# A change to a kernel

A Trainium2 kernel in Tile. Each change is traced through the code before it is run; then its result is given, and at the end why.

## The inputs

From the reference program:

~~~python
D_MODEL = 2048
BATCH = 1
SEQ = 256
DEPTH = 1
DEC_BATCH = 8
DEC_SEQ = 1
PAST_LEN = 256
PAGE_SIZE = 128
W_A = 2048
N_A_GROUPS = 8
A_GROUP = W_A // N_A_GROUPS
CHUNK = 128
W_B = 2048
N_B_BLOCKS = 16
B_BLOCK = W_B // N_B_BLOCKS
CONV_W = 4
C_RG = 8.0
N_HEADS = 16
HEAD_DIM = 128
N_KV = 4
N_IDX_HEADS = 16
IDX_DIM = 64
TOPK_MAX = 256
QBLOCK = 128
N_BRANCH = 3
EPS = 1e-6
SPLIT_SIZES = (W_A, W_A, W_A, W_B, W_B, N_HEADS * HEAD_DIM, N_KV * HEAD_DIM, N_KV * HEAD_DIM, N_IDX_HEADS * IDX_DIM, IDX_DIM, N_IDX_HEADS, N_HEADS * HEAD_DIM, N_BRANCH * D_MODEL)
N_IN = sum(SPLIT_SIZES)
kernel_name = 'hybrid_gmlp_rglru_dsa_decode_step'
_drawn_inputs = setup_inputs
def setup_inputs(seed: int = 0) -> dict:
    kit = iter(jax.random.split(jax.random.key(seed), 40))
    f32 = jnp.float32
    def nrm(shape, s=1.0):
        return jax.random.normal(next(kit), shape, f32) * s
    n_pages = PAST_LEN // PAGE_SIZE
    n_phys = (DEC_BATCH * n_pages * 5) // 4
    a_c = jax.random.uniform(next(kit), (DEPTH, W_B), f32, 0.9, 0.999)
    p = a_c ** (1.0 / C_RG)
    perm = jax.random.permutation(next(kit), n_phys)
    return {
        'x_prompt': nrm((BATCH, SEQ, D_MODEL)),
        'x_sample': nrm((DEC_BATCH, DEC_SEQ, D_MODEL)),
        'c_prompt': nrm((BATCH, D_MODEL)),
        'c_sample': nrm((DEC_BATCH, D_MODEL)),
        'cache_k': nrm((DEPTH, n_phys, PAGE_SIZE, N_KV, HEAD_DIM)),
        'cache_v': nrm((DEPTH, n_phys, PAGE_SIZE, N_KV, HEAD_DIM)),
        'cache_kidx': nrm((DEPTH, n_phys, PAGE_SIZE, IDX_DIM)),
        'state_conv': nrm((DEPTH, DEC_BATCH, CONV_W - 1, W_B)),
        'state_h': nrm((DEPTH, DEC_BATCH, W_B), 0.5),
        'page_table': perm[:DEC_BATCH * n_pages].reshape(DEC_BATCH, n_pages).astype(jnp.int32),
        'w_mod': nrm((DEPTH, D_MODEL, 3 * D_MODEL), 0.5 * D_MODEL ** -0.5),
        'b_mod': nrm((DEPTH, 3 * D_MODEL), 0.01),
        'g_pre': 1.0 + nrm((DEPTH, D_MODEL), 0.02),
        'w_in': nrm((DEPTH, D_MODEL, N_IN), D_MODEL ** -0.5),
        'g_v': 1.0 + nrm((DEPTH, W_A), 0.02),
        'w_s': nrm((DEPTH, N_A_GROUPS, CHUNK, CHUNK), CHUNK ** -0.5),
        'b_s': nrm((DEPTH, N_A_GROUPS, CHUNK), 0.01),
        'w_conv': nrm((DEPTH, CONV_W, W_B), CONV_W ** -0.5),
        'b_conv': nrm((DEPTH, W_B), 0.01),
        'w_rg_a': nrm((DEPTH, N_B_BLOCKS, B_BLOCK, B_BLOCK), B_BLOCK ** -0.5),
        'b_rg_a': nrm((DEPTH, W_B), 0.01),
        'w_rg_x': nrm((DEPTH, N_B_BLOCKS, B_BLOCK, B_BLOCK), B_BLOCK ** -0.5),
        'b_rg_x': nrm((DEPTH, W_B), 0.01),
        'lam': jnp.log(p) - jnp.log1p(-p),
        'w_pa': nrm((DEPTH, W_A, D_MODEL), W_A ** -0.5),
        'w_pb': nrm((DEPTH, W_B, D_MODEL), W_B ** -0.5),
        'w_pc': nrm((DEPTH, N_HEADS * HEAD_DIM, D_MODEL), (N_HEADS * HEAD_DIM) ** -0.5),
        'w_out': nrm((DEPTH, D_MODEL, D_MODEL), D_MODEL ** -0.5),
        'g_post': 1.0 + nrm((DEPTH, D_MODEL), 0.02),
    }
def setup_inputs(seed=0):
    import zlib
    import numpy as np
    out = dict(_drawn_inputs(seed))
    spreads = {}
    factors = {'g_pre': 2.709,
     'g_v': 7.583,
     'b_s': 8.0,
     'b_rg_a': 37.181,
     'b_rg_x': 26.454,
     'g_post': 23.345,
     'b_conv': 3.097}
    for name, (base, spread) in spreads.items():
        noise = np.random.default_rng([zlib.crc32(name.encode()), seed]).standard_normal(out[name].shape)
        drawn = base * np.exp(spread * noise) if base else spread * noise
        out[name] = jnp.asarray(drawn.astype(out[name].dtype))
    for name, factor in factors.items():
        out[name] = (out[name] * factor).astype(out[name].dtype)
    return out
~~~

## The kernel

This version passes the check below.

~~~python
from collections import defaultdict
from contextlib import ExitStack
import concourse.bass as bass
import concourse.tile as tile
from concourse import mybir
from concourse._compat import with_exitstack
F32 = mybir.dt.float32
F32R = mybir.dt.float32r
I32 = mybir.dt.int32
AF = mybir.ActivationFunctionType
OP = mybir.AluOpType
PSUM = bass.MemoryType.PSUM
P = 128
D = 2048
KB = D // P
NP = 256
NS = 8
T = NP + NS
PAGES = 2
N_PHYS = 20
KEYS = 257
EPS = 1e-6
FILL = -3.0e38
TAKEN = -3.4e38
MASKED = -1.0e30
TOPK = 64
SCALE = 128.0 ** -0.5
U, VA, ZA, XB, ZB, Q, K, V, QI, KI, WI, ZC, GM = (
    0, 2048, 4096, 6144, 8192, 10240, 12288, 12800, 13312, 14336, 14400, 14416, 16464)
ORDER = [("ki", 0)]
ORDER += [("k", j) for j in range(4)] + [("v", j) for j in range(4)] + [("qi", j) for j in range(8)]
ORDER += [("va", j) for j in range(KB)] + [("q", j) for j in range(KB)] + [("zc", j) for j in range(KB)]
ORDER += [x for j in range(KB) for x in (("g2", j), ("pc", j))]
ORDER += [x for j in range(KB) for x in (("u", j), ("za", j))]
ORDER += [x for j in range(KB) for x in (("g0", j), ("pa", j))]
ORDER += [x for j in range(KB) for x in (("xb", j), ("zb", j), ("g1", j - 1)) if x[1] >= 0]
ORDER += [("g1", KB - 1)] + [("pb", j) for j in range(KB)] + [("out", j) for j in range(KB)]
EARLY = 32
PIECES = [(0, 1), (1, 1), (2, 2), (4, 4), (8, 4), (12, 4)]
FOLLOW = [[(0, 0, 1), (8, 0, 1), (16, 0, 1)],
          [(0, 1, 1), (24, 0, 2), (8, 1, 1), (28, 0, 2), (16, 1, 1)]]
FOLLOW += [[(j, k0, nk) for j in range(0, EARLY, 8 // nk)] for k0, nk in PIECES[2:]]
GATES = [(0, 8), (8, 8)]
NRAW = 6
AHEAD = 2
NEAR = 60
CUT = 2
MOD_BY = 22
BATCH = [1, 2, 2, 4, 4, 4, 4, 4]
def _mods():
    out, off = [], 0
    for width in [256 * nk for _, nk in PIECES] + [128 * nk for _, nk in GATES]:
        per = max(1, 1024 // width)
        out.append([])
        for k in range(0, KB, per):
            out[-1].append((width, list(range(k, k + per)), off))
            off += width * per * P
    return out
MODS = _mods()
def _stream():
    items, n = [("m", 0, i) for i in range(len(MODS[0]))], 0
    for q, units in enumerate(FOLLOW):
        ms = [("m", q + 1, i) for i in range(len(MODS[q + 1]))] if q + 1 < len(PIECES) else []
        done = 0
        for x, (j, k0, nk) in enumerate(units):
            while done < len(ms) and (x == 2 if q == 0 else done * MOD_BY * len(units) <= x * EARLY * len(ms)):
                items.append(ms[done])
                done += 1
            items.append(("w", n, [(t, k0, nk) for t in range(j, j + 8 // nk)]))
            n += 1
        assert done == len(ms)
    gate = [("m", q, i) for q in range(len(PIECES), len(MODS)) for i in range(len(MODS[q]))]
    units = 0
    for j in range(EARLY, len(ORDER)):
        for k0 in (0, 8):
            items.append(("w", n, [(j, k0, 8)]))
            n += 1
            if gate and ORDER[j][0] in ("u", "za", "g0", "pa"):
                if units % 16 in (2, 4, 6, 8):
                    items.append(gate.pop(0))
                units += 1
    assert not gate
    return items
STREAM = _stream()
C_GPRE, C_GV, C_GPOST, C_BMOD, C_BCONV, C_WCONV, C_BA, C_BX, C_LAM, C_SH, C_SC, C_END = (
    0, 16, 32, 48, 96, 112, 176, 192, 208, 224, 352, 736)
class Tasks:
    def __init__(self):
        self.at = defaultdict(list)
        self.now = 0
    def spawn(self, gen, delay=1):
        self.at[self.now + delay].append(gen)
    def run(self):
        for gen in self.at.pop(self.now, []):
            d = next(gen, None)
            if d is not None:
                self.at[self.now + d].append(gen)
        self.now += 1
    def drain(self):
        while self.at:
            self.run()
@with_exitstack
def trunk_kernel(ctx: ExitStack, tc: tile.TileContext, a: dict, o: dict):
    nc = tc.nc
    act, dve, pool, pe, sp = nc.scalar, nc.vector, nc.gpsimd, nc.tensor, nc.sync
    const = ctx.enter_context(tc.tile_pool(name="const", bufs=1))
    big = ctx.enter_context(tc.tile_pool(name="big", bufs=6))
    wpool = ctx.enter_context(tc.tile_pool(name="wpool", bufs=1))
    work = ctx.enter_context(tc.tile_pool(name="work", bufs=1))
    ps = ctx.enter_context(tc.tile_pool(name="ps", bufs=1, space=PSUM))
    phase = ExitStack()
    ctx.enter_context(tc.manual_schedule())
    def slot(name, dt=F32, shape=(P, KB, T)):
        return big.tile(list(shape), dt, name=name, tag="big")
    def w(name, n=T, dt=F32):
        return work.tile([P, n], dt, name=name, tag="w", bufs=12)
    def acc(name):
        return ps.tile([P, 512], F32, name=name, tag="acc", bufs=3)
    def pss(name):
        return ps.tile([P, 512], F32, name=name, tag="s", bufs=3)
    def pst(name):
        return ps.tile([P, 512], F32, name=name, tag="t", bufs=2)
    copy = lambda out, x, scale=1.0: act.activation(out, x, AF.Copy, scale=scale)
    mul = lambda out, x, y: dve.tensor_tensor(out, x, y, OP.mult)
    add = lambda out, x, y: dve.tensor_tensor(out, x, y, OP.add)
    sub = lambda out, x, y: dve.tensor_tensor(out, x, y, OP.subtract)
    stt = lambda out, x, s, y, p, q: dve.scalar_tensor_tensor(out, x, s, y, op0=p, op1=q)
    f32 = lambda x: x.bitcast(F32)
    ct = const.tile([P, KB, 9], F32, name="ct")
    sp.dma_start(ct.rearrange("p k r -> p (k r)"), a["cT"])
    par = const.tile([P, C_END], F32, name="par")
    cpad = const.tile([P, KB, 32], F32, name="cpad")
    pool.memset(cpad, 0.0)
    ones = const.tile([P, P], F32, name="ones")
    dve.memset(ones, 1.0)
    warm = pst("warm")
    for _ in range(40):
        pe.matmul(warm[:, 0:P], ones, ones, start=True, stop=True)
    jp = w("jp", P, I32)
    pool.iota(jp, pattern=[[1, P]], base=0, channel_multiplier=-1)
    ident = const.tile([P, P], F32, name="ident")
    dve.tensor_scalar(ident, jp, 0.0, None, op0=OP.is_equal)
    def prm(c, k, n=1):
        return par[:, c + k:c + k + n]
    mA = const.tile([P, KB, 9], F32, name="mA")
    mB = const.tile([P, KB, 9], F32, name="mB")
    mG = const.tile([P, KB, 9], F32, name="mG")
    bsc1 = const.tile([P, KB], F32, name="bsc1")
    hb = const.tile([P, 2 * KB], F32, name="hb")
    sqacc = const.tile([P, T], F32, name="sqacc")
    vsr = const.tile([P, KB, NS], F32, name="vsr")
    rowc = const.tile([P, 16], F32, name="rowc")
    xs = const.tile([P, KB, NS], F32, name="xs")
    st = par[:, C_SC:C_END].rearrange("p (k j b) -> p k j b", k=KB, j=3)
    h0 = par[:, C_SH:C_SC].rearrange("p (k b) -> p k b", k=KB)
    tch = w("tch")
    ctf = ct.rearrange("p k r -> p (k r)")
    act.activation(tch[:, :KB * 9], ctf, AF.Tanh, scale=0.5)
    stt(ctf, tch[:, :KB * 9], 1.0, ctf, OP.add, OP.mult)
    dve.tensor_scalar(cpad[:, :, 0:9], ct, 0.5, None, op0=OP.mult)
    cp = phase.enter_context(tc.tile_pool(name="attn", bufs=1))
    def ctile(name, shape, dt=F32, bufs=1):
        return cp.tile(list(shape), dt, name=name, tag=name, bufs=bufs)
    pti = ctile("pti", [P, 16], I32)
    sli = ctile("sli", [NS, 32], I32)
    pool.iota(sli.rearrange("p (c s h) -> p c s h", c=4, s=2), pattern=[[-2, 4], [-1, 2], [0, 4]], base=0,
              channel_multiplier=1)
    sel = ctile("sel", [NS, 4, 32])
    dve.memset(sel, 0.0)
    dve.tensor_scalar(sel[:, :, 0:8], sli.rearrange("p (c x) -> p c x", c=4), 0.0, None, op0=OP.is_equal)
    rep = ctile("rep", [16, NS, 16])
    dve.tensor_copy(rep, ident[0:16, None, 0:16].to_broadcast([16, NS, 16]))
    blk = ctile("blk", [P, NS])
    dve.memset(blk, 1.0)
    pool.affine_select(blk, blk, [[-16, NS]], OP.is_ge, 0.0, base=0, channel_multiplier=1)
    pool.affine_select(blk, blk, [[16, NS]], OP.is_ge, 0.0, base=15, channel_multiplier=-1)
    qipad = ctile("qipad", [P, 4, 64])
    pool.memset(qipad, 0.0)
    qpad = [ctile(f"qpad{i}", [P, 4, 64]) for i in range(2)]
    ppad = [ctile(f"ppad{i}", [P, PAGES, 4, 64]) for i in range(2)]
    for x in (*qpad, *ppad):
        pool.memset(x, 0.0)
    items = STREAM
    m0 = len(MODS[0])
    RAW = {}
    S = {}
    rawx = slot("rawx", shape=(P, 4, 8 * P))
    free = {"w": [wpool.tile([P, 8 * P], F32, name=f"raw{n}") for n in range(NRAW)],
            "m": [wpool.tile([P, 8 * P], F32, name=f"rawm{n}") for n in range(4)]}
    extra = [rawx[:, n, :] for n in range(4)]
    free["m"] += extra
    lent = max(i for i, it in enumerate(items) if it[0] == "m" and it[1] < len(PIECES))
    ahead = {x: [i for i, it in enumerate(items) if it[0] == x] for x in "wm"}
    resting, units = [], [0]
    def next_load(now):
        while resting and resting[0][0] < now:
            r = resting.pop(0)[1]
            if ahead["m"] and (ahead["m"][0] <= lent or not any(r is x for x in extra)):
                free["m"].append(r)
        if ahead["m"] and ahead["m"][0] > lent:
            free["m"] = [x for x in free["m"] if not any(x is y for y in extra)]
        return min((ahead[x][0] for x in "wm" if ahead[x] and free[x]), default=None)
    def load(i):
        it = items[i]
        ahead[it[0]].pop(0)
        r = RAW[i] = free[it[0]].pop(0)
        if it[0] == "m":
            width, ks, off = MODS[it[1]][it[2]]
            n = width * len(ks)
            sp.dma_start(r[:, :n], bass.AP(tensor=a["wmod"].tensor, offset=off, ap=[[n, P], [1, n]]))
        else:
            sp.dma_start(r, a["wall"][it[1]])
    def used(i):
        r = RAW.pop(i)
        if items[i][0] == "m":
            resting.append((units[0], r))
        else:
            free["w"].append(r)
        return r
    NEAR = 60
    SPLIT = {}
    n_split = [0]
    todo = []
    def split_plan(n=AHEAD):
        if ahead["w"] and ahead["w"][0] <= NEAR:
            n = min(n, 1)
        while len(SPLIT) <= n:
            i = n_split[0]
            if i < len(items) and items[i][0] == "m":
                n_split[0] += 1
                continue
            if i not in RAW:
                return
            n_split[0] += 1
            wh = wpool.tile([P, 8 * P], F32R, name="wh", tag="wh", bufs=AHEAD + 1)
            wl = wpool.tile([P, 8 * P], F32R, name="wl", tag="wl", bufs=AHEAD + 1)
            SPLIT[i] = (wh, wl)
            m = 8 * P // CUT
            todo.extend((i, wh, wl, slice(c, c + m)) for c in range(0, 8 * P, m))
    def split_high(n=0):
        i, wh, _, c = todo[n]
        copy(wh[:, c], RAW[i][:, c])
    def split_low():
        i, wh, wl, c = todo.pop(0)
        sub(wl[:, c], RAW[i][:, c], f32(wh[:, c]))
        if c.stop == 8 * P:
            used(i)
    def split_some(n=None):
        for _ in range(len(todo) if n is None else min(n, len(todo))):
            split_high()
            split_low()
    def rstd(out, x, more=None):
        n = out.shape[1]
        v, t = w("nv")[:, 0:n], w("nt")[:, 0:n]
        dve.tensor_scalar(v, x, 1.0 / D, EPS, op0=OP.mult, op1=OP.add)
        if more is not None:
            stt(v, more, 1.0 / D, v, OP.mult, OP.add)
        act.activation(out, v, AF.Sqrt)
        dve.reciprocal(out, out)
        mul(t, out, out)
        stt(t, t, -0.5, v, OP.mult, OP.mult)
        stt(out, t, 1.5, out, OP.add, OP.mult)
    def rstd_rows(sums):
        p = pss("rsP")
        for c, lo in enumerate((0, P, T - P)):
            for i, x in enumerate(sums):
                pe.matmul(p[:, c:c + 1], x[:, lo:lo + P], ones[:, 0:1], start=i == 0, stop=i == len(sums) - 1,
                          skip_group_check=True)
        r, dg = w("rr")[:, 0:3], w("dg")
        rstd(r, p[:, 0:3])
        dve.tensor_scalar(dg[:, 0:P], ident, r[:, 0:1], None, op0=OP.mult)
        dve.tensor_scalar(dg[:, P:NP], ident, r[:, 1:2], None, op0=OP.mult)
        dve.tensor_scalar(dg[:, NP:T], ident[:, P - NS:P], r[:, 2:3], None, op0=OP.mult)
        yield
        p = pss("rbP")
        pe.matmul(p[:, 0:T], ones, dg, start=True, stop=True)
        yield p[:, 0:T]
    xr = slot("xr")
    for i in range(4):
        sp.dma_start(xr[:, 4 * i:4 * i + 4, :], a["xT"][:, 4 * i:4 * i + 4, :])
    while (i := next_load(0)) is not None:
        load(i)
        if i == 1:
            sp.dma_start(par[:, 0:C_SH], a["par"][:, 0:C_SH])
    sp.dma_start(par[:, C_SH:C_END], a["par"][:, C_SH:C_END])
    sp.dma_start(pti, bass.AP(tensor=a["pt"].tensor, offset=0, ap=[[0, P], [1, 16]]))
    act.activation(w("warm")[:, 0:1], ones[:, 0:1], AF.Sqrt)
    sums = [sqacc, w("sqacc2")]
    for k in range(KB):
        s = w("xsq")
        act.activation(sums[k] if k < 2 else s, xr[:, k, :], AF.Square)
        if k > 1:
            add(sums[k % 2], sums[k % 2], s)
    def norm_x():
        add(sqacc, sums[0], sums[1])
        rows = rstd_rows([sqacc])
        next(rows)
        yield
        S["r"] = next(rows)
        yield
        copy(sqacc, S["r"])
        S["r"] = sqacc
    norm = norm_x()
    pool.tensor_copy(xs, xr[:, :, NP:T])
    dve.tensor_scalar(bsc1, prm(C_BMOD, KB, KB), 1.0, None, op0=OP.add)
    dve.tensor_scalar(hb, prm(C_BA, 0, 2 * KB), 0.5, None, op0=OP.mult)
    hh = slot("hh", F32R)
    hl = slot("hl", F32R)
    part = [slot("part0"), slot("part1")]
    tasks = Tasks()
    MOD = {}
    held = []
    done_h = set()
    def groups_of(q):
        width = MODS[q][0][0]
        groups = min(4, width // P)
        return groups, width // groups
    def mod_products(q, m, r):
        width, ks, _ = MODS[q][m]
        groups, n = groups_of(q)
        if m == 0:
            MOD[q] = pst("pmod")
        for x, k in enumerate(ks):
            for g in range(groups):
                c = x * width + g * n
                pe.matmul(MOD[q][32 * g:32 * g + 32, 0:n], cpad[:, k, :], r[:, c:c + n],
                          start=k == 0, stop=k == KB - 1, skip_group_check=True)
    def mod_item(i):
        _, q, m = items[i]
        held.append(i)
        if len(held) < BATCH[q]:
            return
        for x in held:
            mod_products(q, items[x][2], used(x))
        held.clear()
        if m == len(MODS[q]) - 1:
            if q == 0:
                piece = mod_piece(q)
                next(piece)
                next(norm)
                split_plan(0)
                split_high(0)
                for _ in piece:
                    pass
                for n in range(1, CUT):
                    split_high(n)
                for n in range(CUT):
                    split_low()
                next(norm, None)
            elif q < len(PIECES):
                tasks.spawn(mod_piece(q), 0)
                if q == len(PIECES) - 1:
                    tasks.spawn(gather_kix(), 0)
            else:
                tasks.spawn(mod_gate(q - len(PIECES)), 1)
    def mod_turn(q, ms):
        groups, n = groups_of(q)
        r = 32 * groups
        pt = pss("modT")
        for b in range(n // P):
            pe.transpose(pt[:, b * P:b * P + r], ms[0:r, b * P:(b + 1) * P], ident[0:r, 0:r])
        return pt[:, 0:n].rearrange("p (b g r) -> p b g r", b=n // P, g=4)
    def mod_rows(q):
        groups, n = groups_of(q)
        ms = w("ms")
        copy(ms[0:32 * groups, 0:n], MOD.pop(q)[0:32 * groups, 0:n])
        return ms
    def by_k(x, g):
        return x.rearrange("p (g b) r -> p b g r", g=g)
    def by_k1(x, g):
        b = x.shape[1] // g
        return x.rearrange("p (g b) -> p b g", g=g)[:, :, :, None].to_broadcast([P, b, g, 9])
    def mod_piece(q):
        k0, nk = PIECES[q]
        ms = mod_rows(q)
        yield 1
        pt = mod_turn(q, ms)
        ks = slice(k0, k0 + nk)
        g = groups_of(q)[0] // 2
        add(by_k(mB[:, ks, :], g), pt[:, :, 0:g, 0:9], by_k1(prm(C_BMOD, k0, nk), g))
        add(by_k(mA[:, ks, :], g), pt[:, :, g:2 * g, 0:9], by_k1(bsc1[:, ks], g))
        mul(mA[:, ks, :], mA[:, ks, :], prm(C_GPRE, k0, nk)[:, :, None].to_broadcast([P, nk, 9]))
        r = S["r"]
        ts, samples = {}, w("hsm")[:, 0:nk * NS].rearrange("p (k b) -> p k b", k=nk)
        for k in range(k0, k0 + nk + 1):
            if k < k0 + nk:
                t = ts[k] = w("h_")
                stt(t[:, 0:NP], xr[:, k, 0:NP], mA[:, k, 0:1], r[:, 0:NP], OP.mult, OP.mult)
                act.activation(hh[:, k, 0:NP], t[:, 0:NP], AF.Identity, bias=mB[:, k, 0:1])
                if k == k0:
                    mul(samples, xr[:, ks, NP:T], mA[:, ks, 1:9])
                    mul(samples, samples, r[:, None, NP:T].to_broadcast([P, nk, NS]))
                    add(samples, samples, mB[:, ks, 1:9])
                    copy(hh[:, ks, NP:T], samples)
            if k > k0:
                stt(hl[:, k - 1, 0:NP], ts[k - 1][:, 0:NP], mB[:, k - 1, 0:1], f32(hh[:, k - 1, 0:NP]), OP.add,
                    OP.subtract)
                if k == k0 + 1:
                    sub(hl[:, ks, NP:T], samples, f32(hh[:, ks, NP:T]))
                done_h.add(k - 1)
            yield 1
    def mod_gate(q):
        k0, nk = GATES[q]
        ms = mod_rows(len(PIECES) + q)
        yield 1
        pt = mod_turn(len(PIECES) + q, ms)
        ks = slice(k0, k0 + nk)
        add(by_k(mG[:, ks, :], 4), pt[:, :, :, 0:9], by_k1(prm(C_BMOD, 2 * KB + k0, nk), 4))
        mul(mG[:, ks, :], mG[:, ks, :], prm(C_GPOST, k0, nk)[:, :, None].to_broadcast([P, nk, 9]))
    def gather_kix():
        S["pages"] = nc.values_load_multi_w_load_instructions(
            pti[0:1, :], engines=[mybir.EngineType.SP], min_val=0, max_val=N_PHYS - 1,
            skip_runtime_bounds_check_because="a page table holds pages of the caches")[1]
        kix = S["kix"] = slot("kix", shape=(P, NS, KEYS))
        for i in range(NS * PAGES):
            b, g = divmod(i, PAGES)
            sp.dma_start(kix[:, b, g * P:(g + 1) * P], a["cidx"][bass.ds(S["pages"][i] * P, P), :])
            yield 1
    kT = ctile("kT", [P, 4, T])
    vn = ctile("vn", [P, 2, 512])
    vsb = ctile("vsb", [P, 512])
    wiT = ctile("wiT", [16, T])
    kiT = ctile("kiT", [P, T])
    wn = ctile("wn", [P, 2, 16])
    wsel = ctile("wsel", [P, NS])
    score = ctile("score", [P, 384])
    bias = ctile("bias", [P, 384])
    rs = ctile("rs", [P, 2 * KEYS])
    ss, biasr = rs[0:NS, 0:KEYS], rs[:, KEYS:2 * KEYS]
    vs8 = rs[0:NS, 0:512]
    kih, kil = (ctile(name, [P, NP], F32R) for name in ("kih", "kil"))
    def at(name, n=384, bufs=4):
        return cp.tile([P, n], F32, name=name, tag="at", bufs=bufs)
    def post_ki(j, src):
        copy(wiT, src[0:16])
        copy(kiT[64:P, :], src[64:P])
        sp.dma_start(kiT[0:64, :], kiT[64:P, :])
        act.dma_start(o["ki"], kiT[64:P, :])
        pool.tensor_copy(S["kix"][64:P, :, 256], kiT[64:P, NP:T])
        yield 1
        p = pst("wiP")
        for c in range(2):
            pe.transpose(p[:, c * 16:c * 16 + 16], wiT[:, c * P:(c + 1) * P], ident[0:16, 0:16])
        pe.matmul(p[:, 32:32 + NS], rep.rearrange("p b h -> p (b h)"), wiT[:, NP:T], start=True, stop=True,
                  skip_group_check=True)
        dve.tensor_scalar(wn.rearrange("p c h -> p (c h)"), p[:, 0:32], 1.0 / 32, None, op0=OP.mult)
        stt(wsel, p[:, 32:32 + NS], 1.0 / 32, blk, OP.mult, OP.mult)
        yield 2
        copy(kih, kiT[:, 0:NP])
        sub(kil, kiT[:, 0:NP], f32(kih))
        pool.tensor_copy(S["kix"][0:64, :, 256], kiT[0:64, NP:T])
    def post_k(j, src):
        copy(kT[:, j, :], src)
        if j == 3:
            act.dma_start(o["k"], kT)
        return
        yield
    def post_v(j, src):
        vt = w("vt")
        copy(vt, src)
        act.dma_start(o["v"][j], vt)
        yield 1
        p = pst("vP")
        for c in range(2):
            pe.transpose(p[:, c * P:(c + 1) * P], vt[:, c * P:(c + 1) * P], ident)
        pe.transpose(p[0:NS, 256:384], vt[:, NP:T], ident)
        dve.tensor_copy(vn[:, :, j * P:(j + 1) * P], p[:, 0:256].rearrange("p (c d) -> p c d", c=2))
        dve.tensor_copy(vs8[:, j * P:(j + 1) * P], p[0:NS, 256:384])
        if j == 3:
            yield 2
            p = pst("vsP")
            pe.matmul(p, sel.rearrange("b c r -> b (c r)"), vs8, start=True, stop=True)
            copy(vsb, p)
    def post_qi(j, src):
        qs = src[:, NP:T].rearrange("p (c s) -> p c s", c=4)
        for e in range(2):
            for s in range(2):
                pool.tensor_copy(qipad[64 * e:64 * e + 64, :, 48 * s + 2 * j + e],
                                 qs[64 * e:64 * e + 64, :, s])
        qq = [w("qq", n=NP, dt=F32R) for _ in range(2)]
        for e in range(2):
            h, g = slice(64 * e, 64 * e + 64), slice(64 - 64 * e, P - 64 * e)
            copy(qq[e][h], src[h, 0:NP])
            pool.tensor_tensor(qq[e][g], src[h, 0:NP], f32(qq[e][h]), OP.subtract)
        yield 2
        lg = [pss("lgP") for _ in range(2)]
        for e in range(2):
            for lo, hi in ((0, P), (P, NP)):
                for x in (kih, kil):
                    pe.matmul(lg[e][:, lo:lo + hi], qq[e][:, lo:hi], x[:, 0:hi], start=x is kih, stop=x is kil,
                              skip_group_check=True)
        for e in range(2):
            r = at("relu")
            act.activation(r, lg[e][:, 0:384], AF.Relu)
            hd = 2 * j + e
            for c, (lo, hi) in enumerate(((0, P), (P, 384))):
                if hd == 0:
                    dve.tensor_scalar(score[:, lo:hi], r[:, lo:hi], wn[:, c, 0:1], None, op0=OP.mult)
                else:
                    stt(score[:, lo:hi], r[:, lo:hi], wn[:, c, hd:hd + 1], score[:, lo:hi], OP.mult, OP.add)
        if j == 7:
            tasks.spawn(top_k(), 1)
    def causal(x, fill):
        pool.affine_select(x[:, 0:P], x[:, 0:P], [[-1, P]], OP.is_ge, fill, base=0, channel_multiplier=1)
        pool.affine_select(x[:, P:384], x[:, P:384], [[-1, NP]], OP.is_ge, fill, base=P, channel_multiplier=1)
    def top_k():
        causal(score, FILL)
        p = pss("slP")
        for s in range(2):
            for c in range(4):
                b = 2 * c + s
                pe.matmul(p[32 * c:32 * c + 32, 0:KEYS], qipad[:, c, 32 * s:32 * s + 32], S["kix"][:, b, :],
                          start=s == 0, stop=s == 1, skip_group_check=True)
        sr = at("srelu")
        act.activation(sr[:, 0:KEYS], p[:, 0:KEYS], AF.Relu)
        yield 1
        p = pst("ssP")
        pe.matmul(p[0:NS, 0:KEYS], wsel, sr[:, 0:KEYS], start=True, stop=True)
        copy(ss, p[0:NS, 0:KEYS])
        mx = [ctile(f"mx{i}", [P, 8]) for i in range(3)]
        for r in range(TOPK // 8):
            for i, x in enumerate((score[:, P:384], score[:, 0:P])):
                dve.max(mx[i], x)
                dve.match_replace(x, mx[i], x, TAKEN)
            yield 2
        dve.tensor_scalar(bias, score, -3.35e38, MASKED, op0=OP.is_gt, op1=OP.mult)
        causal(bias, MASKED)
        S["gkv"] = [slot(f"gkv{i}", shape=(P, NS, 2, 2, P)) for i in range(2)]
        tasks.spawn(gather(0), 1)
        yield 1
        for r in range(TOPK // 8):
            dve.max(mx[2][0:NS], ss)
            dve.match_replace(ss, mx[2][0:NS], ss, TAKEN)
            if r % 2:
                yield 1
        yield 2
        dve.tensor_scalar(ss, ss, -3.35e38, MASKED, op0=OP.is_gt, op1=OP.mult)
        yield 1
        p = pst("brP")
        pe.matmul(p[:, 0:KEYS], sel.rearrange("b c r -> b (c r)"), ss, start=True, stop=True)
        copy(biasr, p[:, 0:KEYS])
    def post_va(j, src):
        if j == 0:
            S["vA"] = slot("vA", shape=(P, 2, D))
        g = w("ga")
        act.activation(g, src, AF.Gelu_apprx_tanh)
        s = w("gsq")
        act.activation(s, g, AF.Square)
        if j == 0:
            pool.tensor_copy(sqacc, s)
        else:
            pool.tensor_tensor(sqacc, sqacc, s, OP.add)
        pool.tensor_copy(vsr[:, j, :], g[:, NP:T])
        yield 2
        p = pst("vaP")
        for c in range(2):
            pe.transpose(p[:, c * P:(c + 1) * P], g[:, c * P:(c + 1) * P], ident)
        copy(S["vA"][:, :, j * P:(j + 1) * P], p[:, 0:256].rearrange("p (c d) -> p c d", c=2))
        if j == KB - 1:
            yield 56
            p = pst("vnP")
            for c in range(2):
                pe.matmul(p[:, c:c + 1], sqacc[:, c * P:(c + 1) * P], ones[:, 0:1], start=True, stop=True,
                          skip_group_check=True)
            pe.matmul(p[:, 2:2 + NS], ones, sqacc[:, NP:T], start=True, stop=True, skip_group_check=True)
            r = const.tile([P, 10], F32, name="vrs")
            rstd(r, p[:, 0:10])
            for c in range(2):
                yield 1
                dve.tensor_scalar(S["vA"][:, c, :], S["vA"][:, c, :], r[:, c:c + 1], None, op0=OP.mult)
            yield 1
            mul(vsr, vsr, r[:, None, 2:10].to_broadcast([P, KB, NS]))
            mul(vsr, vsr, prm(C_GV, 0, KB)[:, :, None].to_broadcast([P, KB, NS]))
            sp.dma_start(o["gv"], vsr)
    def post_q(h, src):
        n, hh4 = divmod(h, 4)
        if h == 0:
            S["oc"] = slot("oc")
        qt = w("qt")
        copy(qt, src)
        qs = qt[:, NP:T].rearrange("p (c s) -> p c s", c=4)
        for s in range(2):
            dve.tensor_copy(qpad[n % 2][:, :, 36 * s + hh4], qs[:, :, s])
        if hh4 == 3:
            tasks.spawn(sample(n), 8 if n == 2 else 3)
        yield 1
        p = pss("sP")
        pe.matmul(p[:, 0:P], qt[:, 0:P], kT[:, n, 0:P], start=True, stop=True, skip_group_check=True)
        pe.matmul(p[:, P:384], qt[:, P:NP], kT[:, n, 0:NP], start=True, stop=True, skip_group_check=True)
        yield 1
        e = at("e")
        m = softmax(e, [(p[:, 0:P], bias[:, 0:P], 0, P), (p[:, P:384], bias[:, P:384], P, 384)])
        yield 2
        p = pst("pT")
        for i in range(3):
            pe.transpose(p[:, i * P:(i + 1) * P], e[:, i * P:(i + 1) * P], ident)
        et = at("et")
        copy(et, p[:, 0:384])
        yield 2
        p = pst("oP")
        pe.matmul(p[:, 0:NP], vn[:, 0, n * P:(n + 1) * P], et[:, 0:NP], start=True, stop=False,
                  skip_group_check=True)
        pe.matmul(p[:, P:NP], vn[:, 1, n * P:(n + 1) * P], et[:, NP:384], start=False, stop=True,
                  skip_group_check=True)
        copy(S["oc"][:, h, 0:NP], p[:, 0:NP])
    def softmax(e, parts):
        m = ctile("sm", [P, 8], bufs=4)
        for i, (s, b, lo, hi) in enumerate(parts):
            dve.tensor_tensor_reduce(out=e[:, lo:hi], in0=s, in1=b, op0=OP.add, op1=OP.max, scale=1.0,
                                     scalar=FILL, accum_out=m[:, i:i + 1])
        k = len(parts)
        dve.tensor_scalar(m[:, 2:2 + k], m[:, 0:k], -SCALE, None, op0=OP.mult)
        for i, (s, b, lo, hi) in enumerate(parts):
            act.activation(e[:, lo:hi], e[:, lo:hi], AF.Exp, bias=m[:, 2 + i:3 + i], scale=SCALE,
                           accum_out=m[:, 4 + i:5 + i])
        dve.reciprocal(m[:, 6:6 + k], m[:, 4:4 + k])
        for i, (s, b, lo, hi) in enumerate(parts):
            dve.tensor_scalar(e[:, lo:hi], e[:, lo:hi], m[:, 6 + i:7 + i], None, op0=OP.mult)
    def gather(pair):
        for i in range(NS * PAGES):
            half, page = divmod(i, NS)
            sp.dma_start(S["gkv"][half][:, page].rearrange("p w n x -> p (w n x)"),
                         a["ckv"][pair, bass.ds(S["pages"][i] * P, P), :])
            if i % 2:
                yield 1
    def sample(n):
        gkv = S["gkv"]
        h = n % 2
        yield 1
        p = pss("ssP")
        for s in range(2):
            for c in range(4):
                b = 2 * c + s
                pe.matmul(p[32 * c:32 * c + 32, 0:NP], qpad[n % 2][:, c, 32 * s:32 * s + 32],
                          gkv[b // 4][:, PAGES * (b % 4):PAGES * (b % 4) + PAGES, 0, h, :], start=s == 0, stop=s == 1,
                          skip_group_check=True)
        for s in range(2):
            for c in range(4):
                b = NP + 2 * c + s
                pe.matmul(p[32 * c:32 * c + 32, NP:KEYS], qpad[n % 2][:, c, 32 * s:32 * s + 32],
                          kT[:, n, b:b + 1], start=False, stop=s == 1, skip_group_check=True)
        yield 1
        e = at("se")
        softmax(e, [(p[:, 0:KEYS], biasr, 0, KEYS)])
        yield 1
        p = pst("spT")
        for i in range(2):
            pe.transpose(p[:, i * P:(i + 1) * P], e[:, i * P:(i + 1) * P], ident)
        pv = p[:, 0:256].rearrange("p (g c x) -> p g c x", g=2, c=4)
        for s in range(2):
            dve.tensor_copy(ppad[n % 2][:, :, :, 36 * s:36 * s + 4], pv[:, :, :, 4 * s:4 * s + 4])
        yield 1
        p = pst("soP")
        first = True
        for s in range(2):
            for g in range(PAGES):
                for c in range(4):
                    pe.matmul(p[32 * c:32 * c + 32, 0:P], ppad[n % 2][:, g, c, 32 * s:32 * s + 32],
                              gkv[c // 2][:, (2 * c + s) % 4 * PAGES + g, 1, h, :], start=first, stop=s == 1 and g == 1,
                              skip_group_check=True)
                first = False
        if n == 1:
            tasks.spawn(gather(1), 1)
        so = at("so")
        stt(so[:, 0:P], vsb[:, n * P:(n + 1) * P], e[:, 256:257], p[:, 0:P], OP.mult, OP.add)
        yield 1
        p = pst("soT")
        pe.transpose(p[:, 0:P], so[:, 0:P], ident)
        for h in range(4):
            dve.tensor_copy(S["oc"][:, 4 * n + h, NP:T].rearrange("p (c s) -> p c s", c=4),
                            p[:, 0:P].rearrange("p (c s h) -> p c s h", c=4, s=8)[:, :, 0:2, h])
    def hi_lo(j, x, scale=1.0, pair=None):
        ah, al = pair or (S["ah"], S["al"])
        copy(ah[:, j, :], x, scale)
        if scale == 1.0:
            sub(al[:, j, :], x, f32(ah[:, j, :]))
        else:
            stt(al[:, j, :], x, scale, f32(ah[:, j, :]), OP.mult, OP.subtract)
    def operands(j):
        if j == 0:
            S["ah"] = slot("ah", F32R)
            S["al"] = slot("al", F32R)
    def silu2(src):
        t = w("tz")
        act.activation(t, src, AF.Tanh, scale=0.5)
        d = w("dz")
        stt(d, t, 1.0, src, OP.add, OP.mult)
        return d
    def post_zc(j, src):
        d = silu2(src)
        if j < 8:
            yield 8 - j
        operands(j)
        x = w("xc_")
        stt(x, S["oc"][:, j, :], 0.5, d, OP.mult, OP.mult)
        hi_lo(j, x)
    G = {}
    def post_g(j, src):
        t = G[j] = w("tg")
        act.activation(t, src, AF.Tanh, scale=0.5)
        return
        yield
    def post_pc(j, src):
        if j == 0:
            S["mg"] = slot("mg")
        stt(S["mg"][:, j, :], G.pop(j), 1.0, src, OP.add, OP.mult)
        return
        yield
    def post_pa(j, src):
        x = w("gp")
        stt(x, G.pop(j), 1.0, src, OP.add, OP.mult)
        pool.tensor_tensor(S["mg"][:, j, :], S["mg"][:, j, :], x, OP.add)
        return
        yield
    def post_g1(j, src):
        act.activation(S["tg"][:, j, :], src, AF.Tanh, scale=0.5)
        return
        yield
    def post_pb(j, src):
        if j == 0:
            S["mh"] = slot("mh", F32R)
            S["ml"] = slot("ml", F32R)
        x = w("gp")
        stt(x, S["tg"][:, j, :], 1.0, src, OP.add, OP.mult)
        add(x, x, S["mg"][:, j, :])
        hi_lo(j, x, 0.5, (S["mh"], S["ml"]))
        return
        yield
    def post_u(j, src):
        operands(j)
        g = j // 2
        gu = w("gu")
        act.activation(gu, src, AF.Gelu_apprx_tanh)
        p = pss("spP")
        for c in range(2):
            pe.matmul(p[:, c * P:(c + 1) * P], S["vA"][:, c, j * P:(j + 1) * P], S["wsT"][:, g, :], start=True,
                      stop=True, skip_group_check=True)
        yield 1
        x = w("sp")
        stt(x[:, 0:NP].rearrange("p (c i) -> p c i", c=2), p[:, 0:NP].rearrange("p (c i) -> p c i", c=2),
            prm(C_GV, j), S["bsb"][:, None, g, :].to_broadcast([P, 2, P]), OP.mult, OP.add)
        dve.tensor_scalar(x[:, NP:T], vsr[:, j, :], rowc[:, g:g + 1], rowc[:, 8 + g:9 + g], op0=OP.mult, op1=OP.add)
        mul(x, x, gu)
        G[j] = x
    def post_za(j, src):
        d = silu2(src)
        x = G.pop(j)
        stt(x, x, 0.5, d, OP.mult, OP.mult)
        hi_lo(j, x)
        return
        yield
    def post_xb(j, src):
        operands(j)
        xp = S["xp"][j % 3]
        copy(xp[:, 3:3 + T], src)
        xc = w("xc")
        taps = [prm(C_WCONV, i * KB + j) for i in range(4)]
        act.activation(xc[:, 0:NP], src[:, 0:NP], AF.Identity, bias=prm(C_BCONV, j), scale=taps[3])
        for i in range(3):
            stt(xc[:, 0:NP], xp[:, i:i + NP], taps[i], xc[:, 0:NP], OP.mult, OP.add)
        stt(xc[:, NP:T], src[:, NP:T], taps[3], S["cs"][:, j, :], OP.mult, OP.add)
        pool.tensor_copy(S["convo"][:, j, 0:3], xp[:, NP:NP + 3])
        pool.tensor_copy(S["convo"][:, j, 19:27], xp[:, 3 + NP:3 + T])
        yield 1
        wgh, wgl, xch, xcl = S["gate"]
        copy(wgh, S["wrg"][:, :, j, :])
        pool.tensor_tensor(wgl, S["wrg"][:, :, j, :], f32(wgh), OP.subtract)
        copy(xch, xc)
        pool.tensor_tensor(xcl, xc, f32(xch), OP.subtract)
        yield 1
        p = [pss("gaP"), pss("giP")]
        for i in range(2):
            for n, (x, y) in enumerate(((wgh, xch), (wgh, xcl), (wgl, xch))):
                pe.matmul(p[i][:, 0:T], x[:, i, :], y, start=n == 0, stop=n == 2)
        yield 1
        tr, ti = w("tr"), w("ti")
        act.activation(tr, p[0][:, 0:T], AF.Tanh, bias=hb[:, j:j + 1], scale=0.5)
        act.activation(ti, p[1][:, 0:T], AF.Tanh, bias=hb[:, KB + j:KB + j + 1], scale=0.5)
        dve.tensor_scalar(tr, tr, 1.0, S["cl"][:, j:j + 1], op0=OP.add, op1=OP.mult)
        aa, th = w("aa"), w("th")
        act.activation(aa, tr, AF.Exp)
        act.activation(th, tr, AF.Tanh, scale=-1.0)
        stt(ti, ti, 1.0, xc, OP.add, OP.mult)
        a2 = w("a2")
        pool.tensor_tensor(a2, aa, aa, OP.mult)
        stt(th, a2, 1.0, th, OP.add, OP.mult)
        yield 1
        act.activation(th, th, AF.Sqrt, scale=0.25)
        mul(ti, ti, th)
        h = w("h")
        dve.tensor_tensor_scan(h[:, 0:NP], aa[:, 0:NP], ti[:, 0:NP], 0.0, OP.mult, OP.add)
        mul(h[:, NP:T], aa[:, NP:T], h0[:, j, :])
        add(h[:, NP:T], h[:, NP:T], ti[:, NP:T])
        pool.tensor_copy(S["hout"][:, j, :], h[:, NP - 1:T])
        yield 1
        x = w("hx")
        stt(x, h, 0.5, G.pop(j), OP.mult, OP.mult)
        hi_lo(j, x)
        if j == KB - 1:
            sp.dma_start(o["conv"], S["convo"])
            sp.dma_start(o["h"], S["hout"])
    def post_zb(j, src):
        G[j] = silu2(src)
        return
        yield
    def post_out(j, src):
        if j == 0:
            S["o"] = slot("o")
            S["x"] = slot("x", shape=(P, 2, D))
            sp.dma_start(S["x"], a["xp"].rearrange("(c p) d -> p c d", c=2))
            act.activation(w("warm")[:, 0:1], ones[:, 0:1], AF.Sqrt)
        s = sqacc if j == 0 else w("osq")
        act.activation(s, src, AF.Square)
        if 0 < j < KB - 1:
            pool.tensor_tensor(sqacc, sqacc, s, OP.add)
        S["osq"] = s
        dve.tensor_scalar(S["o"][:, j, 0:NP], src[:, 0:NP], mG[:, j, 0:1], None, op0=OP.mult)
        mul(S["o"][:, j, NP:T], src[:, NP:T], mG[:, j, 1:9])
        return
        yield
    POST = dict(ki=post_ki, k=post_k, v=post_v, qi=post_qi, va=post_va, q=post_q, zc=post_zc, g2=post_g, pc=post_pc,
                u=post_u, za=post_za, g0=post_g, pa=post_pa, xb=post_xb, zb=post_zb, g1=post_g1, pb=post_pb,
                out=post_out)
    def start_a():
        phase.close()
        ab = phase.enter_context(tc.tile_pool(name="branches", bufs=1))
        S["wsT"] = ab.tile([P, 8, P], F32, name="wsT")
        S["bsb"] = ab.tile([P, 8, P], F32, name="bsb")
        sp.dma_start(S["wsT"], a["wsT"])
        sp.dma_start(S["bsb"].rearrange("p g i -> p (g i)"),
                     bass.AP(tensor=a["bs"].tensor, offset=0, ap=[[0, P], [1, 1024]]))
        sp.dma_start(rowc, bass.AP(tensor=a["bs"].tensor, offset=1024, ap=[[0, P], [1, 16]]))
        pool.affine_select(S["wsT"], S["wsT"], [[0, 8], [1, P]], OP.is_ge, 0.0, base=0, channel_multiplier=-1)
        S["tg"] = ab.tile([P, KB, T], F32, name="tg")
        S["xp"] = [ab.tile([P, 3 + T], F32, name=f"xp{i}") for i in range(3)]
        for x in S["xp"]:
            pool.memset(x[:, 0:3], 0.0)
        S["gate"] = [ab.tile([P, 2, P], F32R, name=f"wg{i}") for i in range(2)]
        S["gate"] += [ab.tile([P, T], F32R, name=f"xcs{i}") for i in range(2)]
        S["convo"] = ab.tile([P, KB, 27], F32, name="convo")
        S["hout"] = ab.tile([P, KB, 9], F32, name="hout")
        S["cl"] = ab.tile([P, KB], F32, name="cl")
        log_sigmoid(ab, S["cl"], prm(C_LAM, 0, KB))
        pool.tensor_copy(S["convo"][:, :, 3:19].rearrange("p k (j b) -> p k j b", j=2), st[:, :, 1:3, :])
        cs = S["cs"] = ab.tile([P, KB, NS], F32, name="cs")
        ct_ = ab.tile([P, KB, NS], F32, name="ct_")
        for i in range(3):
            x = ct_ if i else cs
            taps = prm(C_WCONV, i * KB, KB)[:, :, None].to_broadcast([P, KB, NS])
            pool.tensor_tensor(x, st[:, :, i, :], taps, OP.mult)
            y = x if i else prm(C_BCONV, 0, KB)[:, :, None].to_broadcast([P, KB, NS])
            pool.tensor_tensor(cs, cs, y, OP.add)
    def log_sigmoid(ab, out, x):
        t = [ab.tile([P, KB], F32, name=f"ls{i}") for i in range(4)]
        dve.tensor_scalar(t[0], x, -1.0, None, op0=OP.mult)
        dve.tensor_tensor(t[0], t[0], x, OP.min)
        act.activation(t[0], t[0], AF.Exp)
        dve.tensor_scalar(t[1], t[0], 2.0, None, op0=OP.add)
        dve.reciprocal(t[1], t[1])
        mul(t[0], t[0], t[1])
        mul(t[1], t[0], t[0])
        last = 19
        dve.tensor_scalar(t[2], t[1], 1.0 / last, 1.0 / (last - 2), op0=OP.mult, op1=OP.add)
        for d in range(last - 4, 0, -2):
            mul(t[2], t[2], t[1])
            dve.tensor_scalar(t[2], t[2], 1.0 / d, None, op0=OP.add)
        mul(t[2], t[2], t[0])
        dve.tensor_scalar(t[3], x, 0.0, 4.0, op0=OP.min, op1=OP.mult)
        stt(out, t[2], -8.0, t[3], OP.mult, OP.add)
    def start_b():
        S["wrg"] = slot("wrg", shape=(P, 2, KB, P))
        sp.dma_start(S["wrg"], a["wrg"])
    BEFORE = {("pc", 8): start_a, ("pa", 2): start_b}
    RHS = dict(pc="a", pa="a", pb="a", out="m")
    ACC = {}
    def product(j, k0, nk, wh, wl):
        kind, f = ORDER[j]
        if k0 == 0 and (kind, f) in BEFORE:
            BEFORE[kind, f]()
        early = j < EARLY
        last = k0 + nk == KB
        if early or k0 == 0:
            ACC[j] = pss("acc") if early and not last and j % 4 == 3 else acc("acc")
        c = ACC[j]
        xh, xl = {None: (hh, hl), "a": (S.get("ah"), S.get("al")), "m": (S.get("mh"), S.get("ml"))}[RHS.get(kind)]
        assert RHS.get(kind) or done_h.issuperset(range(k0, k0 + nk))
        for kk in range(nk):
            k = k0 + kk
            for n, (x, y) in enumerate(((wh, xh), (wh, xl), (wl, xh))):
                pe.matmul(c[:, 0:T], x[:, kk * P:(kk + 1) * P], y[:, k, :],
                          start=n == 0 and (kk == 0 if early else k == 0),
                          stop=n == 2 and (kk == nk - 1 if early else k == KB - 1))
        if early:
            pj = part[j // KB][:, j % KB, :]
            if k0 == 0:
                (copy if j % 2 else dve.tensor_copy)(pj, c[:, 0:T])
            elif not last:
                add(pj, c[:, 0:T], pj)
            else:
                x = w("sum")
                add(x, c[:, 0:T], pj)
                tasks.spawn(POST[kind](f, x), 1)
        elif last:
            tasks.spawn(POST[kind](f, c[:, 0:T]), 1)
        tasks.run()
    for i, it in enumerate(items):
        while (x := next_load(units[0])) is not None:
            load(x)
        if i == 1:
            next(norm)
        late = it[0] == 'w' and ORDER[it[2][0][0]][0] == "zb"
        pieces = len(it[2]) if it[0] == "w" else 0
        if i >= m0 and not late:
            split_plan()
            split_some(CUT // 2 if pieces > 2 else None)
        if it[0] == "m":
            mod_item(i)
            continue
        units[0] += 1
        wh, wl = SPLIT.pop(i)
        col = 0
        for j, k0, nk in it[2]:
            product(j, k0, nk, wh[:, col:col + nk * P], wl[:, col:col + nk * P])
            col += nk * P
            if col == 4 * P:
                split_some()
        if late:
            split_plan(AHEAD - 1)
            split_some()
    tasks.drain()
    banks = {}
    def turn(c, g):
        p = banks[c, g] = (acc if len(banks) < 3 else pss if len(banks) < 5 else pst)("oT")
        for i in range(4):
            pe.transpose(p[:, i * P:(i + 1) * P], S["o"][:, 4 * g + i, c * P:(c + 1) * P], ident)
    def sums_of(p, x):
        for c in range(2):
            pe.matmul(p[:, c:c + 1], x[:, c * P:(c + 1) * P], ones[:, 0:1], start=True, stop=True,
                      skip_group_check=True)
        pe.matmul(p[:, 2:10], ones, x[:, NP:T], start=True, stop=True, skip_group_check=True)
    p = pss("rsP")
    r = w("rr")[:, 0:10]
    turn(0, 0)
    sums_of(p, sqacc)
    sums_of(p[:, 16:26], S["osq"])
    rstd(r, p[:, 0:10], p[:, 16:26])
    order = [(0, 0), (0, 1), (1, 1), (1, 0), (0, 2), (1, 2), (0, 3), (1, 3)]
    for c, g in order[1:]:
        turn(c, g)
    yt = slot("yt", shape=(P, 2, 512))
    for c, g in order:
        if (c, g) == (0, 3):
            x = S["o"][:, :, NP:T]
            mul(x, x, r[:, None, 2:10].to_broadcast([P, KB, NS]))
            add(xs, x, xs)
            sp.dma_start(o["ys"], xs)
        y = S["x"][:, c, g * 512:(g + 1) * 512]
        if (c, g) in ((1, 0), (1, 2)):
            t = yt[:, g // 2, :]
            act.activation(t, banks[c, g], AF.Copy, scale=r[:, c:c + 1])
            pool.tensor_tensor(y, y, t, OP.add)
        else:
            stt(y, banks[c, g], r[:, c:c + 1], y, OP.mult, OP.add)
        sp.dma_start(o["yp"][c * P:(c + 1) * P, g * 512:(g + 1) * 512], y)
    phase.close()
def _layout(i):
    import numpy as np
    cols = dict(u=U, va=VA, za=ZA, xb=XB, zb=ZB, q=Q, k=K, v=V, qi=QI, zc=ZC, g0=GM, g1=GM + D, g2=GM + 2 * D)
    mats = dict(pa="w_pa", pb="w_pb", pc="w_pc", out="w_out")
    w_in = i["w_in"][0]
    wall = np.zeros((sum(x[0] == "w" for x in STREAM), P, 8, P), np.float32)
    tiles = {}
    for n, (kind, j) in enumerate(ORDER):
        if kind == "ki":
            t = np.zeros((KB, P, P), np.float32)
            v = w_in.reshape(KB, P, -1)
            t[:, :, 0:16] = v[:, :, WI:WI + 16]
            t[:, :, 64:P] = v[:, :, KI:KI + 64]
        else:
            m, c = (i[mats[kind]][0], j * P) if kind in mats else (w_in, cols[kind] + j * P)
            t = m[:, c:c + P].reshape(KB, P, P)
        tiles[n] = t
    for kind, n, blocks in STREAM:
        if kind == "w":
            at = 0
            for j, k0, nk in blocks:
                wall[n, :, at:at + nk] = tiles[j][k0:k0 + nk].transpose(1, 0, 2)
                at += nk
    wm = i["w_mod"][0].reshape(KB, P, 3, D)
    cols_of = [np.concatenate([wm[:, :, t, k0 * P:(k0 + nk) * P] for t in (0, 1)], 2) for k0, nk in PIECES]
    cols_of += [wm[:, :, 2, k0 * P:(k0 + nk) * P] for k0, nk in GATES]
    wmod = np.concatenate([np.concatenate([v[k] for k in ks], 1).reshape(-1)
                           for v, loads in zip(cols_of, MODS) for _, ks, _ in loads])[None]
    def feat(x):
        return np.moveaxis(x.reshape(x.shape[:-1] + (KB, P)), -1, 0)
    x = np.concatenate([i["x_prompt"][0], i["x_sample"][:, 0]], 0)
    c = np.concatenate([i["c_prompt"], i["c_sample"]], 0)
    par = np.concatenate([feat(v).reshape(P, -1) for v in (
        i["g_pre"][0], i["g_v"][0], i["g_post"][0], i["b_mod"][0].reshape(3, D), i["b_conv"][0], i["w_conv"][0],
        i["b_rg_a"][0], i["b_rg_x"][0], i["lam"][0])] + [
        feat(i["state_h"][0]).transpose(0, 2, 1).reshape(P, -1),
        feat(i["state_conv"][0]).transpose(0, 3, 2, 1).reshape(P, -1)], 1)
    ins = dict(
        wall=wall.reshape(-1, P, 8 * P), wmod=wmod, par=par,
        xp=i["x_prompt"][0], xT=feat(x).transpose(0, 2, 1), cT=feat(c).transpose(0, 2, 1).reshape(P, -1),
        pt=i["page_table"].reshape(1, -1),
        ckv=np.stack([i["cache_k"][0].transpose(0, 3, 2, 1), i["cache_v"][0]], 2).reshape(
            -1, P, 2, 2, 2 * P).transpose(3, 0, 1, 2, 4).reshape(2, -1, 4 * P),
        cidx=np.concatenate([i["cache_kidx"][0].transpose(0, 2, 1)] * 2, 1).reshape(-1, P),
        wsT=i["w_s"][0].transpose(2, 0, 1),
        bs=np.concatenate([i["b_s"][0].reshape(-1), i["w_s"][0, :, 0, 0], i["b_s"][0, :, 0]])[None],
        wrg=np.stack([i["w_rg_a"][0], i["w_rg_x"][0]]).transpose(2, 0, 1, 3))
    return {k: np.ascontiguousarray(v) for k, v in ins.items()}
OUTS = dict(yp=(NP, D), ys=(P, KB, NS), k=(P, 4, T), v=(4, P, T), ki=(64, T), conv=(P, KB, 27), h=(P, KB, 9), gv=(P, KB, NS))
def _build(nc, ins):
    a = {n: nc.dram_tensor(f"in_{n}", v.shape, mybir.dt.from_np(v.dtype), kind="ExternalInput").ap()
         for n, v in ins.items()}
    o = {n: nc.dram_tensor(f"out_{n}", s, F32, kind="ExternalOutput").ap() for n, s in OUTS.items()}
    with tile.TileContext(nc) as tc:
        trunk_kernel(tc, a, o)
def _results(r):
    import numpy as np
    yp, ys, k, v, ki, conv, h, gv = (np.asarray(r[f"out_{n}"]) for n in OUTS)
    def rows(x):
        return np.ascontiguousarray(x.transpose(2, 1, 0).reshape(x.shape[2], -1))
    kt = k.transpose(2, 1, 0)
    vt = v.transpose(2, 0, 1)
    kit = ki.T
    cv = conv.transpose(2, 1, 0).reshape(27, D)
    hr = rows(h)
    c = np.ascontiguousarray
    return (c(yp[None]), c(rows(ys)[:, None]), c(kt[None, None, :NP]), c(vt[None, None, :NP]), c(kit[None, None, :NP]),
            c(cv[None, None, 0:3]), c(hr[None, 0:1]), c(kt[None, NP:, None]), c(vt[None, NP:, None]),
            c(kit[None, NP:, None]), c(cv[3:].reshape(1, 3, NS, D).transpose(0, 2, 1, 3)), c(hr[None, 1:]),
            c(rows(gv)[None, :, None]))
def kernel(**inputs):
    import numpy as np
    import concourse.bacc as bacc
    from concourse.bass_utils import run_bass_kernel_spmd
    ins = _layout({n: np.asarray(v) for n, v in inputs.items()})
    nc = bacc.Bacc("TRN2", target_bir_lowering=False, num_devices=1, dynamic_dma_scratch_size=1024)
    _build(nc, ins)
    r = run_bass_kernel_spmd(nc, [{f"in_{n}": v for n, v in ins.items()}], core_ids=[0])
    return _results(r.results[0])
~~~

## The check

Each version is built for the chip and then run in the instruction-level simulator with its race detector on. The run must end, and the outputs must be finite and agree with the reference within bounds. A version can fail by a data race, a semaphore race, a deadlock, NaN or inf, wrong values, a read of memory that it has not written, or a refusal by the build. The simulator fills memory that was never written with NaN and refuses most reads of bytes that still belong to an earlier tile. Tile gives a tile its slot at its first write; tiles of one tag take their slots in the order in which the code first writes them, while other ready work may be reordered; a deadlock over slots is found when the kernel is built.

## Change 1, to the kernel above

~~~diff
--- before.py
+++ after.py
@@ -482,13 +482,13 @@
             h, g = slice(64 * e, 64 * e + 64), slice(64 - 64 * e, P - 64 * e)
             copy(qq[e][h], src[h, 0:NP])
             pool.tensor_tensor(qq[e][g], src[h, 0:NP], f32(qq[e][h]), OP.subtract)
-        yield 2
+        yield 3 if j < 7 else 2
         lg = [pss("lgP") for _ in range(2)]
         for e in range(2):
-            for lo, hi in ((0, P), (P, NP)):
-                for x in (kih, kil):
-                    pe.matmul(lg[e][:, lo:lo + hi], qq[e][:, lo:hi], x[:, 0:hi], start=x is kih, stop=x is kil,
-                              skip_group_check=True)
+            for x in (kih, kil):
+                for lo, hi in ((P, NP), (0, P)):
+                    pe.matmul(lg[e][:, lo:lo + hi], qq[e][:, lo:hi], x[:, 0:hi], start=x is kih and lo > 0,
+                              stop=x is kil, skip_group_check=True)
         for e in range(2):
             r = at("relu")
             act.activation(r, lg[e][:, 0:384], AF.Relu)
~~~

### Trace

1. Inventory, in diff order.
   - `yield 2` becomes `yield 3 if j < 7 else 2`. This moves the second half of `post_qi` one tick later for j = 0..6. It affects how long the two `qq` tiles (tag "w", 12 slots) live and when `lgP` (tag "s", 3 banks), `relu` (tag "at", 4 slots) and `score` are used.
   - The matmul loops swap nesting. The order is now kih wide, kih narrow, kil wide, kil narrow. `start` is set only for `x is kih and lo > 0`, and `stop` for `x is kil`. The region is `lg[e]`, columns 0:128 and 128:384 of one bank.

2. Ticks. Every `product` ends in `tasks.run()`. In the last early pass (k 12..15), take tick t for ORDER index t. ki is 0, k is 1..4, v is 5..8, qi is 9..16, and va starts at 17. `tasks.spawn(..., 1)` starts `post_qi(j)` at tick 10+j. The resume was at 12+j; it is now 13+j for j < 7 and stays 19 for j = 7.

3. Does j = 6 overtake j = 7, or the reverse? j = 6 starts at 16 and resumes at 19. j = 7 starts at 17 and resumes at 19. `self.at[19]` receives j = 6 at tick 16 and j = 7 at tick 17, and `run` walks the list in that order. `score` is therefore still accumulated for heads 0..15 ascending. `hd == 0` initialises it at tick 13, before head 2 at tick 14.

4. Does `top_k` start too early? It is spawned by j = 7 at tick 19 and runs at tick 20. All heads have been issued by then, and its tick is the same as before.

5. Are the `qq` tiles overtaken in the "w" rotation? Each tick first makes `w("sum")`, then runs the `post_qi` resumes, then new posts.
   - For j = 0: tick 10 makes two qq; tick 11 makes sum, qq, qq; tick 12 makes sum, qq, qq; tick 13 makes sum; then the matmuls read. That is 2+3+3+1 = 9 allocations counted from its first qq, under 12.
   - In tick 13 the resume was queued at tick 10, before `post_qi(3)` was queued at tick 12, so the reader precedes the next qq pair.
   - For j = 6: tick 16 makes two; tick 17 makes three; tick 18 makes sum, `ga`, `gsq`; tick 19 makes sum. That is again 9.
   - For j = 7: tick 17 makes two, tick 18 three, tick 19 one, giving 6.
   No slot needs a release that is issued after its waiting writer.

6. Other long-lived "w" tiles: `vt` of v3 is made at tick 9 and read at 10. `ga` of va0 is made at 18 and read at 20, with about 6 allocations between. `src` of qi is read only before the yield. `mod_piece` for k 12..15 must have filled `done_h` before these products, by the assert. None of these intervals grows.

7. PSUM tag "s": can tick 19 block with four `lgP` tiles on three banks? j = 6 issues matmuls and both Relu reads before j = 7 makes its pair. The fourth tile waits for a read already issued on ScalarE. That Relu writes an `at` tile whose earlier readers on VectorE are also already issued. No cycle forms. Last-pass accumulators use `acc("acc")` because `last` is true, so they stay out of tag "s".

8. Written bits. The first matmul, kih wide, has start=True. The Trainium skill's PSUM page says this clears the bits of the whole bank on the quadrants written, then writes columns 128:384. `qq[e][:, lo:hi]` has 128 columns, so all four quadrants are covered. kih narrow then has start=False on 0:128, where the bits are clear, so it overwrites stale bank contents and sets the bits. kil wide and kil narrow find their bits set and add.

9. Would the opposite order have hurt? Putting the narrow block first with the start on the wide one would clear the narrow bits and lose kih. The tuple `((P, NP), (0, P))` puts the wide block first, so no start follows a partial sum in that bank. The same holds for e = 1 in its own bank.

10. Shapes: wide writes `lg[:, 128:384]`, 256 columns from `x[:, 0:256]`. Narrow writes 0:128 from `x[:, 0:128]`. Both K are 128 and the operands stay F32R. The Relu reads 0:384, all written. The matmuls of both columns precede it in the code, so its dependencies cover all four.

11. Inputs: `kih`/`kil` are written by `post_ki` at tick 4 and `wn` at tick 2, well before tick 13.

12. Weighing: the riskiest access is kih narrow with start=False on columns not yet written in this group. `start=x is kih and lo > 0`, with the wide block first, closes it through the bank-wide clear. The slot interval of 9 out of 12 closes the deadlock question. The forecast is a pass.

Verdict before the run: it passes the check (chance of passing: 94 in 100).

### Result

The version passed the check. It also gave the right result on a Trainium2 chip.

## Why change 1 passed

A near version read memory that it had not written, or went out of bounds:

~~~text
RuntimeError: Attempt to read data for sbuf tensor gkv1_3997 (id: 363) accessed memory that's potentially conflicting with
  - part1_250 (line 114, id: 63)
~~~

From that version to this one:

~~~diff
--- before.py
+++ after.py
@@ -483,11 +483,11 @@
             copy(qq[e][h], src[h, 0:NP])
             pool.tensor_tensor(qq[e][g], src[h, 0:NP], f32(qq[e][h]), OP.subtract)
-        yield 3
+        yield 3 if j < 7 else 2
         lg = [pss("lgP") for _ in range(2)]
         for e in range(2):
             for x in (kih, kil):
                 for lo, hi in ((P, NP), (0, P)):
-                    pe.matmul(lg[e][:, lo:lo + hi], qq[e][:, lo:hi], x[:, 0:hi], start=x is kih, stop=x is kil,
-                              skip_group_check=True)
+                    pe.matmul(lg[e][:, lo:lo + hi], qq[e][:, lo:hi], x[:, 0:hi], start=x is kih and lo > 0,
+                              stop=x is kil, skip_group_check=True)
         for e in range(2):
             r = at("relu")
~~~

It could most easily have broken in the handover from `top_k` to `sample(0)`. No code waits for the gather: its writes must simply come before the reads in tick order, counting a tick per `product`. With `else 2`, `post_qi(7)` resumes at 19 and `top_k` runs at 20. Its loop ends at 37, and `gather(0)` issues two loads a tick from 38 to 45. From ORDER index 32 on, a block takes two ticks. `post_q(3)` therefore runs at 42, `sample(0)` starts at 45 and reads `gkv` at 46, one tick after the last load.

The near version's plain `yield 3` moves the gather to 39..46. In tick 46 `sample` comes first in the list, because at 45 it stood ahead of `gather`. It reads pages 6 and 7 of `gkv1`, which are not yet loaded. Those bytes still belong to `part1`, as the message says. The rule comes from the code and the check: a read issued before its write finds the earlier tile.

The near version also had `start=x is kih` with the wide block first. By the PSUM page's bank-wide clear, the narrow start would make kil overwrite the wide kih product. `and lo > 0` prevents it.

The trace in hindsight. The forecast was right. Steps 8 and 9 rightly decided the accumulation flags. Step 4 holds the deciding fact for the gather, "its tick is the same as before", but it tests only whether `top_k` is too early. The danger was lateness: load 45, read 46, which the trace never counted. Step 12 therefore names a real risk but misses the one the near run shows.

Step 6 is off: "with about 6 allocations between". Recounted after `ga` of va0: `gsq`, then `sum`, `ga`, `gsq`, then `sum`, which is 5.

The counts 9, 9 and 6 of step 5 and the ticks of steps 2 and 3 recount correctly. The pass settles the slot doubts of steps 5 and 7 for the build.

To carry over. When a change alters a `yield` in a tick-scheduled kernel, follow the spawned chain to its last load and compare that tick, and the list order within it, with the first read. When start flags move, check that no later start on the same quadrants of the bank follows a partial sum.
